# A change to a kernel

A Trainium2 kernel in raw Bass. Each change is traced through the code before it is run; then its result is given, and at the end why.

## The inputs

From the reference program:

~~~python
D_MODEL = 1024
BATCH = 1
SEQ = 1024
DEPTH = 2
SSM_HEADS = 16
SSM_HEAD_DIM = 64
SSM_INNER = SSM_HEADS * SSM_HEAD_DIM
SSM_GROUPS = 2
SSM_STATE = 128
SSM_CONV = 5
SSM_CHUNK = 128
SSM_XBC = SSM_INNER + 2 * SSM_GROUPS * SSM_STATE
POOL_WIDTH = D_MODEL
POOL_WINDOWS = (2, 4, 8, 16)
POOL_GROUP = POOL_WIDTH // len(POOL_WINDOWS)
EVEN_IN = SSM_INNER + SSM_XBC + 2 * SSM_HEADS + POOL_WIDTH
EVEN_MIX = SSM_INNER + POOL_WIDTH
ATT_HEADS = 8
ATT_HEAD_DIM = 64
ATT_BLOCK = 128
REL_BUCKETS = 32
REL_MAX_DIST = 128
FF = 2816
FF_CONV = 3
EPS = 1e-6
N_EVEN = (DEPTH + 1) // 2
N_ODD = DEPTH // 2
kernel_name = 'hybrid_ssd_pool_diffattn_encoder'
~~~

The reference program's inputs, by name, type and shape:

~~~text
x: float32 [1, 1024, 1024]
c: float32 [1, 1024]
norm_g: float32 [2, 4, 1024]
w_ada: float32 [2, 1024, 6144]
b_ada: float32 [2, 6144]
e_w_in: float32 [1, 1024, 3616]
e_conv_w: float32 [1, 5, 1536]
e_conv_b: float32 [1, 1536]
e_dt_bias: float32 [1, 2, 16]
e_a_log: float32 [1, 2, 16]
e_d_skip: float32 [1, 16]
e_ssm_norm: float32 [1, 1024]
e_pool_w: float32 [1, 4, 256, 256]
e_pool_scale: float32 [1, 1024]
e_w_out: float32 [1, 2048, 1024]
o_w_qkv: float32 [1, 1024, 3072]
o_lam_q1: float32 [1, 64]
o_lam_k1: float32 [1, 64]
o_lam_q2: float32 [1, 64]
o_lam_k2: float32 [1, 64]
o_subln: float32 [1, 128]
o_w_o: float32 [1, 1024, 1024]
rel_table: float32 [32, 8]
f_w_up: float32 [2, 1024, 5632]
f_conv_w: float32 [2, 3, 2816]
f_conv_b: float32 [2, 2816]
f_w_down: float32 [2, 2816, 1024]
~~~

## The kernel

This version passes the check below. Parts that the changes do not touch are left out, as marked.

~~~python
from contextlib import ExitStack
import numpy as np
import concourse.bass as bass
from concourse import mybir
P = 128
SEQ = 1024
D = 1024
KT = D // P
CH = SEQ // P
HALF = 512
SSM_HEADS, SSM_HEAD_DIM, SSM_GROUPS, SSM_STATE = 16, 64, 2, 128
HPG = SSM_HEADS // SSM_GROUPS
# ... lines 13 to 16 left out
EPS = 1e-6
LAM_INIT = 0.8 - 0.6 * float(np.exp(-0.3))
MASKED = -float(2 ** 100)
STRIP = 2048 - P
F32 = mybir.dt.float32
F32R = mybir.dt.float32r
ALU = mybir.AluOpType
ACT = mybir.ActivationFunctionType
ds = bass.ds
P_BADA, P_C, P_SSMN, P_PSC, P_SUBLN = 0, 96, 104, 112, 120
P_NG, P_CW = 0, 64
P_FCW, P_FCB, P_CB = 0, 66, 110
U_DT, U_U, U_XS, U_Z = 0, 1, 9, 21
# ... lines 30 to 38 stand in the diff
        base = (nc.sbuf_base + 31) // 32 * 32
        KB = 1024
        def at(name, kb, shape, dt=F32):
            return nc.alloc_sbuf_tensor_at(name, shape, dt, offset=base + int(kb * KB))
        def sem(name):
            return ctx.enter_context(nc.semaphore(name))
        X = at("x_res", 0, [P, KT, SEQ])
        Hh = at("h_hi", 32, [P, KT, SEQ], F32R)
        Hl = at("h_lo", 64, [P, KT, SEQ], F32R)
        w_raw = at("w_raw", 96, [P, 2, 1024])
        w_hi = at("w_hi", 104, [P, 2, 1024], F32R)
        w_lo = at("w_lo", 112, [P, 2, 1024], F32R)
        AR = 120
# ... lines 52 to 61 left out
        ada_w0 = at("ada_w_first", 32, [P, ADA_START // 2, 8, 512])
        CPW = 1028
        cp = at("conv_in", AR + 64, [P, 2, CPW])
        ca = at("conv_acc", AR + 72.25, [P, 2, SEQ])
        UPW = 1040
        up = at("pool_in", AR, [P, 2, UPW])
        ta = at("pool_a", AR + 8.25, [P, 2, UPW])
        tb = at("pool_b", AR + 16.5, [P, 2, UPW])
        pg = at("pool_g", AR + 25, [P, 2, SEQ])
        pool_w = at("pool_w", AR + 33, [P, 8, 256])
        edge = at("pool_edge", AR + 41, [P, 4, 16])
        dt_row = at("dt_rows", AR + 42, [P, SEQ])
        MS = AR + 82
        ident = at("ident", MS, [P, P])
        ones = at("ones", MS + 0.5, [P, P])
        par = at("params", MS + 1, [P, 4, P])
        mods = at("mods", MS + 3, [P, 96])
        coef = at("coef", MS + 3.375, [P, 8, 8])
        cs_c = at("silu_c", MS + 3.625, [P, 8])
        std = at("std", MS + 3.6875, [P, 8])
        rs = at("rstd", MS + 3.75, [P, 8])
        eps = at("eps", MS + 3.8125, [P, 8])
        lamv = at("lam_v", MS + 3.875, [P, 8])
# ... lines 85 to 90 stand in the diff
            return nc.dram_tensor(name, shape, F32, kind="Internal").ap()
        z_dram = scratch("z_scratch", [KT, P, SEQ])
        yp_dram = scratch("yp_scratch", [KT, P, SEQ])
        acc_dram = scratch("acc_scratch", [KT, P, SEQ])
        o_dram = scratch("o_scratch", [ATT_HEADS, P, SEQ])
        dt_dram = scratch("dt_scratch", [32, SEQ])
        f_dram = scratch("bias_scratch", [ATT_HEADS, 2048])
        skew_dram = scratch("skew_scratch", [ATT_HEADS, P, STRIP])
        s_phase = sem("phase_done")
        s_loaded = [sem("w_loaded0"), sem("w_loaded1")]
        s_hi, s_lo, s_used = sem("w_hi_done"), sem("w_lo_done"), sem("w_used")
        s_par, s_xin = sem("params_loaded"), [sem("x_loaded0"), sem("x_loaded1")]
        s_atl, s_lam, s_f, s_fc, s_fs, s_strip = (sem("att_tables_loaded"), sem("lambda_steps"), sem("bias_rows_done"),
                                                  sem("bias_rows_copied"), sem("bias_saved"), sem("strip_loaded"))
        s_lexp = sem("lambda_exp")
        s_ident = sem("pool_constants_done")
# ... lines 107 to 111 left out
        s_adaL, s_mods = [sem("ada_loaded0"), sem("ada_loaded1")], sem("mods_done")
        s_adaP, s_adaV, s_apc, s_avc = (sem("ada_batch_pool"), sem("ada_batch_dve"), sem("ada_step_pool"),
                                        sem("ada_step_dve"))
        s_red = sem("ada_part_summed")
# ... lines 116 to 125 left out
        s_yps = [sem("yp_saved0"), sem("yp_saved1")]
        s_dts = sem("dt_saved")
# ... lines 128 to 147 left out
        def gemm_tile(pe, u0, ps, nk=KT, cw=P, m=0, rh=None, rl=None, k_wait=None, ks=None):
            s = u0 % 2
            for k in ks or range(nk):
# ... lines 151 to 154 left out
                for n in range(2):
                    o, c = ps[:, n * HALF:(n + 1) * HALF], slice(n * HALF, (n + 1) * HALF)
                    pe.matmul(o, wh, rh[:, k, c], start=(k == 0), stop=False)
                    pe.matmul(o, wh, rl[:, k, c], start=False, stop=False)
                for n in range(2):
                    o, c = ps[:, n * HALF:(n + 1) * HALF], slice(n * HALF, (n + 1) * HALF)
# ... lines 161 to 178 left out
        def o_square_dve(dve, e, k):
# ... lines 180 to 182 left out
            dve.tensor_tensor(sq_sum[:], sq_sum[:], sq[:, k % 2], ALU.add).then_inc(s_addV, 1)
# ... lines 184 to 187 left out
        def add_squares(eng, e, dst, src, added):
            eng.wait_ge(s_sq, KT * e + max(dst, src) + 1)
            eng.tensor_tensor(O[:, dst], O[:, dst], O[:, src], ALU.add).then_inc(added, 1)
        def sums_pe(pe, tile, first=True, last=True):
            for c in range(CH):
                mm = pe.matmul(pM[:, 1, c:c + 1], tile[:, c * P:(c + 1) * P], ones[:, 0:1],
                               start=(first and c == 0), stop=last, skip_group_check=True)
            if last:
                mm.then_inc(s_squ, 1)
        def rows_slot(e):
            return int(e == 5)
        def rows_pe(pe, e):
            pe.wait_ge(s_rs, e + 1)
            for c in range(CH):
                last = pe.matmul(pM[:, rows_slot(e), c * P:(c + 1) * P], rs[:, c:c + 1].to_broadcast([P, P]), ident[:],
                                 start=True, stop=True)
            last.then_inc(s_R, 1)
        def std_act(act, e):
            act.wait_ge(s_squ, e + 1)
            act.activation(std[:, 0:8], pM[:, 1, 0:8], ACT.Sqrt, bias=eps[:, 0:1], scale=1.0 / D).then_inc(s_std, 1)
# ... lines 208 to 210 left out
        def scale_dve(dve, e, src, a):
            dve.wait_ge(s_R, e + 1)
            for k in range(KT):
                dve.scalar_tensor_tensor(O[:, k], src[:, k], a(k), pM[:, rows_slot(e)], ALU.mult, ALU.mult).then_inc(s_t1, 1)
# ... lines 215 to 220 left out
        def residual(who, eng, e, g):
# ... lines 222 to 237 left out
            elif who == "dve":
                rstd_dve(eng, e)
                for k in scale_dve(eng, e, O, g):
                    if k not in RES_POOL:
                        eng.wait_ge(s_t1, KT * e + k + 1)
                        eng.tensor_tensor(X[:, k], X[:, k], O[:, k], ALU.add).then_inc(s_resV, 1)
# ... lines 244 to 250 left out
            else:
                for k in RES_POOL:
                    eng.wait_ge(s_t1, KT * e + k + 1)
                    eng.tensor_tensor(X[:, k], X[:, k], O[:, k], ALU.add).then_inc(s_resP, 1)
                    if k == 0 and not last:
                        add_squares(eng, e + 1, 0, 1, s_addP)
        def norm(who, eng, e, src, a, b, between=None):
            between = between or (lambda eng: None)
            n = splits[e]
            def lo(k, done):
# ... lines 261 to 263 left out
                if b and who == "dve":
                    i = eng.scalar_tensor_tensor(Hl[:, k], O[:, k], b(k), Hh[:, k].bitcast(F32), ALU.add, ALU.subtract)
# ... lines 266 to 296 left out
        def normed(pe, e, also=None):
# ... lines 298 to 308 left out
        def mod_of(layer, which):
            return lambda k: mods[:, layer * 48 + which * 8 + k:layer * 48 + which * 8 + k + 1]
        def ada_owner(b):
            if b in ADA_POOL:
                return s_adaP, ADA_POOL.index(b) + 1
            if b < ADA_START:
                return s_adaV, ADA_DVE.index(b) + 1
            return s_adaV, len(ADA_DVE) + b - ADA_START + 1
        def ada_src(eng, b):
            if b < ADA_START:
                eng.wait_ge(s_adaF[b // 2], 16)
                return ada_w0[:, b // 2, :, (b % 2) * 256:(b % 2) * 256 + 256]
            eng.wait_ge(s_adaL[b % 2], 16 * ((b - ADA_START) // 2 + 1))
            return ada_w[:, b % 2]
        def ada_dve(dve, b):
            w = ada_src(dve, b)
            n = 7 * (ada_owner(b)[1] - 1)
            for k in range(KT):
                c = cs_c[:, k:k + 1]
                if k:
                    dve.wait_ge(s_avc, n + k)
                if k == KT - 1 and b >= 2:
                    dve.wait_ge(s_red, b - 1)
                if k == 0:
                    dve.tensor_scalar(w[:, 0], w[:, 0], c, None, ALU.mult).then_inc(s_avc, 1)
                elif k < KT - 1:
                    dve.scalar_tensor_tensor(w[:, 0], w[:, k], c, w[:, 0], ALU.mult, ALU.add).then_inc(s_avc, 1)
                else:
                    dve.scalar_tensor_tensor(ada_r[b % 2][:], w[:, k], c, w[:, 0], ALU.mult, ALU.add).then_inc(s_adaV, 1)
        def ada_pool(pool, b):
            w = ada_src(pool, b)
            n = 3 * (ada_owner(b)[1] - 1)
            c = cs_c[:].rearrange("p (k o) -> p k o", o=1).to_broadcast([P, KT, 256])
            pool.tensor_tensor(w, w, c, ALU.mult).then_inc(s_apc, 1)
            pool.wait_ge(s_apc, n + 1)
            pool.tensor_tensor(w[:, 0:4], w[:, 0:4], w[:, 4:8], ALU.add).then_inc(s_apc, 1)
            pool.wait_ge(s_apc, n + 2)
            pool.tensor_tensor(w[:, 0:2], w[:, 0:2], w[:, 2:4], ALU.add).then_inc(s_apc, 1)
            pool.wait_ge(s_apc, n + 3)
            if b == ADA_POOL[0]:
                pool.wait_ge(s_addV, KT - 1)
            if b >= 2:
                pool.wait_ge(s_red, b - 1)
# ... lines 352 to 357 stand in the diff
            last.then_inc(s_red, 1)
        def ada_load(sp, b):
            if b >= ADA_START + 2:
                sp.wait_ge(*ada_owner(b - 2))
            l, c = divmod(b * 256, 6 * D)
            sp.dma_start(ada_w[:, b % 2], unit_src(io["w_ada"][l], 0, 8, c, 256)).then_inc(s_adaL[b % 2], 16)
        w_in = io["e_w_in"][0]
        w_out = io["e_w_out"][0]
        def pool_tile(j):
            return 2 * (3 - j // 2) + j % 2
        def in_cols(u):
            if u < U_U:
                return 1024 + SSM_XBC + 32 - P
            if u < U_XS:
                return 1024 + SSM_XBC + 32 + pool_tile(u - U_U) * P
            if u < U_Z:
                return 1024 + (u - U_XS) * P
            return (u - U_Z) * P
        def ada_of(u):
            if u < U_U:
                return []
            if u < U_XS:
                return [ADA_START + 2 * (u - U_U), ADA_START + 2 * (u - U_U) + 1]
# ... lines 381 to 387 stand in the diff
            def prow(tile, r0, ap):
                nonlocal n_par
                sp.dma_start(rows[r0:r0 + ap.shape[0], tile, :], ap).then_inc(s_par, 16)
                n_par += 1
            prow(0, P_BADA, io["b_ada"].rearrange("l (r c) -> (l r) c", c=P))
            prow(0, P_C, io["c"].rearrange("a (r c) -> (a r) c", c=P))
            prow(0, P_SSMN, io["e_ssm_norm"].rearrange("a (r c) -> (a r) c", c=P))
            prow(0, P_PSC, io["e_pool_scale"].rearrange("a (r c) -> (a r) c", c=P))
            prow(0, P_SUBLN, io["o_subln"])
            prow(1, P_NG, io["norm_g"].rearrange("l j (r c) -> (l j r) c", c=P))
            prow(1, P_CW, io["e_conv_w"][0].rearrange("j (r c) -> (j r) c", c=P))
            prow(2, P_FCW, io["f_conv_w"][0].rearrange("j (r c) -> (j r) c", c=P))
            prow(2, P_FCB, io["f_conv_b"].rearrange("l (r c) -> (l r) c", c=P))
# ... lines 401 to 407 left out
            for n in range(2):
                sp.dma_start(xin[:, :, n * HALF:(n + 1) * HALF],
                             io["x"][0].rearrange("(c p) d -> p c d", p=P)[:, :, n * HALF:(n + 1) * HALF]
                             ).then_inc(s_xin[n], 16)
            for n in range(ADA_START // 2):
# ... lines 413 to 424 left out
            for u in range(0, U_OUTB):
                if u + 3 < U_OUTB:
                    load_unit(sp, u + 3, 0, unit_src(w_in, 0, 8, in_cols(u + 3), P))
                elif u + 3 < U_OUTB + 2:
                    load_unit(sp, u + 3, 0, unit_src(w_out, 8, 8, (u + 3 - U_OUTB) * P, P))
                for b in ada_of(u + 1) if u + 1 < U_OUTB else ():
                    ada_load(sp, b)
            stream_rest(sp)
        def stream_rest(sp):
# ... lines 434 to 437 left out
            pairs(U_OUTB + 2, 6, lambda j: unit_src(w_out, 8, 8, (j + 2) * P, P))
# ... lines 439 to 463 left out
                        src = unit_src(wu, 0, 8, (j % 2) * FF + (j // 2) * P + i * 512, P)
                    else:
                        src = unit_src(wd, i * 4, 4, (j - 8) * 256, 256)
                    sp.dma_start(w_raw[:, s, :].rearrange("p (k c) -> p k c", k=src.shape[1]), src
                                 ).then_inc(s_loaded[s], 16)
            for j in range(4):
                load_unit(sp, u0 + 60 + j, 0, unit_src(wu, 0, 8, (j % 2) * FF + (20 + j // 2) * P, P))
            for j in range(2):
                load_unit(sp, u0 + 64 + j, 0, unit_src(wd, 20, 2, j * 512, 512))
        def setup_pool(pool):
            pool.memset(ident[:], 0.0).then_inc(s_ident, 1)
            pool.memset(ones[:], 1.0).then_inc(s_ident, 1)
# ... lines 476 to 482 stand in the diff
            pool.dma_start(f_dram, frow[:]).then_inc(s_fs, 16)
            pool.wait_ge(s_cs, 1)
            for b in ADA_POOL:
                ada_pool(pool, b)
# ... lines 487 to 493 stand in the diff
            last.then_inc(s_parT, 1)
            pe.wait_ge(s_lam, 1)
            pe.matmul(pG[:, 0, 0:2], ones[0:64, :], lamv[0:64, 4:6], start=True, stop=True).then_inc(s_f, 1)
            pe.wait_ge(s_lexp, 1)
            pe.wait_ge(s_atl, 96)
            for n in range(4):
                pe.matmul(pG[0:8, n // 2, (n % 2) * HALF:(n % 2) * HALF + HALF], relt[:], onehot[:, n * HALF:(n + 1) * HALF],
                          start=True, stop=True).then_inc(s_f, 1)
            for j in range(KT):
                if j % 4 == 0:
                    pe.wait_ge(s_xin[j // 4], 16)
                if j < 2:
# ... lines 506 to 508 left out
                for c in range(CH):
                    last = pe.transpose(pG[:, j % 2, c * P:(c + 1) * P], xin[:, c, j * P:(j + 1) * P], ident[:])
# ... lines 511 to 516 left out
        def setup_act(act):
            act.wait_ge(s_parC, 4)
            act.activation(cs_c[:], par[:, 0, P_C:P_C + 8], ACT.Silu).then_inc(s_cs, 1)
# ... lines 520 to 522 left out
        def setup_dve(dve):
            dve.wait_ge(s_parT, 1)
            for t in range(4):
                dve.tensor_copy(par[:, t, 0:PR[t]], pM[:, 0, t * P:t * P + PR[t]]).then_inc(s_parC, 1)
# ... lines 527 to 530 left out
            dve.scalar_tensor_tensor(nlam[:, 0:1], nlam[:, 2:3], -LAM_INIT, nlam[:, 1:2], ALU.add, ALU.subtract
                                     ).then_inc(s_lam, 1)
            dve.wait_ge(s_parC, 4)
            dve.tensor_scalar(nlam[:, 4:5], par[:, 0, P_SUBLN:P_SUBLN + 1], 1.0 - LAM_INIT, None, ALU.mult
                              ).then_inc(s_lam, 1)
            for n in range(4):
                dve.wait_ge(s_f, n + 2)
                dve.tensor_scalar(frow[:, n * HALF:(n + 1) * HALF], pG[0:8, n // 2, (n % 2) * HALF:(n % 2) * HALF + HALF],
# ... lines 539 to 546 left out
            ada_dve(dve, ADA_DVE[0])
        def ada_direct_pe(pe, b):
            w = ada_src(pe, b)
            for m in range(2):
                for k in range(KT):
                    last = pe.matmul(pM[:, 1, 512 + 2 * b + m:513 + 2 * b + m], w[:, k, m * P:(m + 1) * P], cs_c[:, k:k + 1],
                                     start=(k == 0), stop=(k == KT - 1), skip_group_check=True)
            last.then_inc(s_red, 1)
        def ada_first_pe(pe):
            for b in range(2, ADA_START):
                if b in ADA_PE:
                    ada_direct_pe(pe, b)
                else:
                    ada_pe(pe, b)
# ... lines 561 to 563 left out
        def first_mods_dve(dve):
            ada_dve(dve, ADA_DVE[1])
            for u in range(2):
                split_lo(dve, u)
            ada_dve(dve, ADA_DVE[2])
            dve.wait_ge(s_red, ADA_START)
            dve.wait_ge(s_parC, 4)
            dve.tensor_tensor(mods[:, 0:16], pM[:, 1, 512:528], par[:, 0, 0:16], ALU.add).then_inc(s_mods, 1)
            dve.wait_ge(s_mods, 1)
            scale_coef(dve, 0, 0)
            dve.wait_ge(s_small, 1)
        def scale_coef(dve, layer, half):
            m = mods[:, layer * 48 + half * 24 + 8:layer * 48 + half * 24 + 16]
            g = par[:, 1, P_NG + layer * 32 + half * 16:P_NG + layer * 32 + half * 16 + 8]
            dve.scalar_tensor_tensor(coef[:, layer * 4 + half * 2], m, 1.0, g, ALU.add, ALU.mult).then_inc(s_small, 1)
        def gate_coef(dve, layer, half):
            m = mods[:, layer * 48 + half * 24 + 16:layer * 48 + half * 24 + 24]
            g = par[:, 1, P_NG + layer * 32 + half * 16 + 8:P_NG + layer * 32 + half * 16 + 16]
            dve.tensor_tensor(coef[:, layer * 4 + half * 2 + 1], m, g, ALU.mult).then_inc(s_small, 1)
# ... lines 583 to 585 left out
        def inproj_pe(pe):
            def unit(u, hook=None):
                pe.wait_ge(s_lo, u + 1)
                ev_in_wait(pe, u)
                gemm_tile(pe, u, pG[:, u % 2], rh=Hh, rl=Hl, k_wait=hook).then_inc(s_used, 1)
            def pool_product(n):
                pe.wait_ge(s_pg, 2 * (n + 1))
                g = 3 - n
                for m in range(2):
                    for n in range(2):
                        q = 4 * (3 - g) + 2 * m + n
                        if q >= 3:
                            pe.wait_ge(s_ype, q - 2)
                        for k in range(2):
                            last = pe.matmul(pM[:, (q % 3) // 2, (q % 3) % 2 * HALF:(q % 3) % 2 * HALF + HALF],
# ... lines 601 to 624 stand in the diff
            act.activation(dt_row[96:128, :], pG[96:128, 0, :], ACT.Copy).then_inc(s_evin[0], 1)
            split_hi(act, 2)
# ... lines 627 to 635 stand in the diff
            for j in range(8):
                u = U_U + j
                act.wait_ge(s_used, u + 1)
                split_hi(act, u + 2)
                if j >= 2:
                    act.wait_ge(s_pg, j - 1)
                act.activation(up[:, j % 2, 8:8 + SEQ], pG[:, u % 2], ACT.Copy).then_inc(s_evin[u % 2], 1)
                if u >= 3 and u % 2 == 1:
                    for q in range(4):
                        yp_evac(4 * ((u - 3) // 2) + q)
            for q in range(4):
# ... lines 647 to 652 stand in the diff
                act.wait_ge(s_used, u + 1)
                split_hi(act, u + 2)
                act.activation(cp[:, s, 2:2 + SEQ], pG[:, u % 2], ACT.Copy).then_inc(s_evin[u % 2], 1)
                act.wait_ge(s_evin[u % 2], u // 2 + 1)
# ... lines 657 to 663 stand in the diff
                    silu(j - 1)
            for j in range(8):
                u = U_Z + j
                s = j % 2
                act.wait_ge(s_used, u + 1)
                split_hi(act, u + 2)
                if j == 0:
                    silu(11)
                if j >= 2:
                    act.wait_ge(s_zs[s], 16 * (j // 2))
                act.activation(cp[:, s, 0:SEQ], pG[:, u % 2], ACT.Silu).then_inc(s_evin[u % 2], 1)
        def inproj_dve(dve):
            for s in range(2):
                dve.memset(up[:, s, 0:8], 0.0).then_inc(s_init, 1)
                dve.memset(up[:, s, 8 + SEQ:UPW], 0.0).then_inc(s_init, 1)
                dve.memset(cp[:, s, 0:2], 0.0).then_inc(s_init, 1)
                dve.memset(cp[:, s, 2 + SEQ:CPW], 0.0).then_inc(s_init, 1)
            dve.wait_ge(s_init, 8)
            split_lo(dve, 2)
            dve.wait_ge(s_pconst, 32)
            e = 0
            adds = 0
            for j in range(8):
                u, s, g = U_U + j, j % 2, 3 - j // 2
# ... lines 688 to 694 stand in the diff
                dve.tensor_tensor(w[:, s, SEQ:SEQ + 8], w[:, s, SEQ:SEQ + 8], edge[:, g, 8:16], ALU.mult
                                  ).then_inc(s_edge, 1)
                e += 2
                dve.wait_ge(s_edge, e)
                if j >= 2:
# ... lines 700 to 705 stand in the diff
                dve.wait_ge(s_tap, j + 1)
                for k in range(1, 5):
                    if k > 1:
                        dve.wait_ge(s_cch, 3 * j + k - 1)
                    dve.scalar_tensor_tensor(ca[:, s], cp[:, s, k:k + SEQ], par[:, 1, P_CW + k * 12 + j:P_CW + k * 12 + j + 1],
                                             ca[:, s], ALU.mult, ALU.add).then_inc(s_cch if k < 4 else s_conv, 1)
                for b in ada_of(u):
                    ada_dve(dve, b)
            for j in range(8):
                split_lo(dve, U_Z + j + 2)
# ... lines 716 to 728 stand in the diff
            pool.dma_start(dt_dram, dt_row[96:128, :]).then_inc(s_dts, 16)
            adds = 0
            for j in range(8):
                u, s, g = U_U + j, j % 2, 3 - j // 2
                pool.wait_ge(s_evin[u % 2], u // 2 + 1)
                if j >= 2:
                    pool.wait_ge(s_pg, j - 1)
                for lv, (src, dst, off, lo, hi) in enumerate(((up, ta, None, 1, 1040), (ta, tb, 1, 2, 1039),
                                                              (tb, ta, 2, 4, 1037), (ta, tb, 4, 8, 1032))[:g + 1]):
                    l, r = (lo - 1, lo) if off is None else (lo - off, lo + off)
                    n = hi - lo
                    if lv:
                        pool.wait_ge(s_win, adds)
                    pool.tensor_tensor(dst[:, s, lo:hi], src[:, s, l:l + n], src[:, s, r:r + n], ALU.add
                                       ).then_inc(s_win, 1)
                    adds += 1
                if u >= 3 and u % 2 == 1:
                    yp_save(pool, (u - 3) // 2)
            yp_save(pool, 3)
            for j in range(8):
                u = U_Z + j
                pool.wait_ge(s_evin[u % 2], u // 2 + 1)
                pool.dma_start(z_dram[j], cp[:, j % 2, 0:SEQ]).then_inc(s_zs[j % 2], 16)
            for s in range(2):
                pool.wait_ge(s_zs[s], 64)
                pool.wait_ge(s_yps[s], 64)
            pool.wait_ge(s_dts, 16)
# ... lines 756 to 762 stand in the diff
            for part, (k0, k1) in enumerate(((0, LOAD_A), (LOAD_A, n))):
                pool.dma_start(dst[:, k0:k1], dram[k0:k1].rearrange("k p s -> p k s")).then_inc(s_ypl[part], 16)
        s_oh, s_ol = sem("split_hi_done"), sem("split_lo_done")
        s_evb, s_accs = sem("outb_evacuated"), [sem("acc_saved0"), sem("acc_saved1")]
        def split_O_act(act, n):
            for k in range(KT):
                if k in (0, LOAD_A):
                    act.wait_ge(s_ypl[k > 0], 16 * (n + 1))
                act.activation(Hh[:, k], O[:, k], ACT.Copy).then_inc(s_oh, 1)
        def split_O_dve(dve, n):
            for k in range(KT):
                dve.wait_ge(s_oh, KT * n + k + 1)
                dve.tensor_tensor(Hl[:, k], O[:, k], Hh[:, k].bitcast(F32), ALU.subtract).then_inc(s_ol, 1)
        def gemm8_pe(pe, u0, ev, k_wait=None):
            def body(i, s):
                pe.wait_ge(s_lo, u0 + s + 1 + 2 * i)
                gemm_tile(pe, u0 + s, pG[:, s], rh=Hh, rl=Hl, k_wait=k_wait if i is first else None
                          ).then_inc(s_used, 1)
            first = 0
            body(first, 0)
            body(first, 1)
            with pe.Fori(1, 4) as i:
                for s in range(2):
                    pe.wait_ge(ev, s - 1 + 2 * i)
# ... lines 787 to 792 stand in the diff
            for j in range(8):
                act.wait_ge(s_used, U_OUTB + j + 1)
                if j >= 2:
                    act.wait_ge(s_accs[j % 2], 16 * (j // 2))
                act.activation(O[:, j % 2], pG[:, j % 2], ACT.Copy).then_inc(s_evb, 1)
                split_hi(act, U_OUTB + j + 2)
        def outb_dve(dve):
# ... lines 800 to 805 stand in the diff
                pool.wait_ge(s_evb, j + 1)
                pool.dma_start(acc_dram[j], O[:, j % 2]).then_inc(s_accs[j % 2], 16)
            for s in range(2):
                pool.wait_ge(s_accs[s], 64)
        xS = at("x_S", 32, [P, CH, 1024])
        yS = at("y_S", 64, [P, CH, 1024])
        BS = at("B_S", AR + 48, [P, CH, 256])
        Gm = at("G_scores", AR + 56, [P, 2, SEQ])
        tri = at("tri", AR + 64, [P, 2, P])
        mask = at("mask", AR + 65, [P, 2, P])
        maskR = at("mask_r", AR + 66, [P, 2, P], F32R)
        identR = at("ident_r", AR + 67, [P, P], F32R)
        T2 = at("cs_rows", AR + 68, [64, SEQ], F32R)
# ... lines 819 to 858 left out
        def ssd1_pool(pool):
# ... lines 860 to 883 left out
            pool.tensor_copy(identR[:], ident[:]).then_inc(s_sc, 1)
# ... lines 885 to 887 left out
        def ssd1_pe(pe):
            for c in range(CH):
# ... lines 890 to 892 left out
                for j in range(KT):
                    last = pe.transpose(pG[:, s, j * P:(j + 1) * P], xbc[:, j, c * P:(c + 1) * P], ident[:])
                last.then_inc(s_xst[s], 1)
                if c == 3:
                    pe.wait_ge(s_sdl, 64)
                    for cc in range(CH):
                        last = pe.transpose(pM[:, 0, cc * 32:(cc + 1) * 32], dtT[:, cc * P:(cc + 1) * P],
                                            ident[0:32, 0:32])
                    last.then_inc(s_bt, 1)
            pe.wait_ge(s_sp, 1)
            for c in range(CH):
                for g in range(2):
                    o = (c % 4) * 256 + g * P
                    last = pe.transpose(pM[:, c // 4, o:o + P], xbc[:, 8 + g, c * P:(c + 1) * P], ident[:])
# ... lines 907 to 915 left out
            for g in range(2):
                for c in range(CH):
                    cc = slice(c * P, (c + 1) * P)
                    last = pe.matmul(pM[:, g, cc], xbc[:, 8 + g, cc], xbc[:, 10 + g, cc], start=True, stop=True)
                last.then_inc(s_bt, 1)
            pe.wait_ge(s_csc, 2)
            for c in range(CH):
                last = pe.transpose(pG[0:32, 1, c * P:(c + 1) * P], csS[:, c], ident[:])
            last.then_inc(s_cs2, 1)
        def ssd1_act(act):
# ... lines 926 to 936 left out
            for g in range(2):
                act.wait_ge(s_bt, g + 3)
                act.activation(Gm[:, g], pM[:, g], ACT.Copy)
            act.wait_ge(s_cs2, 2)
            act.activation(T2[0:32, :], pG[0:32, 1], ACT.Copy).then_inc(s_T2h, 1)
        def ssd1_dve(dve):
# ... lines 943 to 950 left out
            then(dve.tensor_tensor(v3, pM[:, 0, 0:256].rearrange("p (c h) -> p c h", c=CH),
                                   dtb[:].rearrange("p (o h) -> p o h", o=1).to_broadcast([P, CH, 32]), ALU.add))
            then(dve.scalar_tensor_tensor(ax, v, -1.0, v, ALU.mult, ALU.max))
            dve.wait_ge(s_spe, 1)
            then(dve.tensor_scalar(d, e, 2.0, None, ALU.add))
# ... lines 956 to 959 left out
            for k in (13, 11, 9, 7, 5, 3):
                then(dve.scalar_tensor_tensor(p, p, 1.0 / k, z2, ALU.add, ALU.mult))
            then(dve.scalar_tensor_tensor(p, p, 1.0, z, ALU.add, ALU.mult))
            then(dve.tensor_scalar(r, v, 0.0, None, ALU.max))
            then(dve.scalar_tensor_tensor(dtS[:].rearrange("p c h -> p (c h)"), p, 2.0, r, ALU.mult, ALU.add))
# ... lines 965 to 969 left out
            for h in range(2):
                dve.tensor_copy(BS[:, 4 * h:4 * h + 4].rearrange("p c n -> p (c n)"), pM[:, h]).then_inc(s_bc, 1)
# ... lines 972 to 989 left out
        def diag_pe(pe):
            def y_of(h):
# ... lines 992 to 994 left out
                ps = pM[:, (h % 4) // 2, (h % 2) * HALF:(h % 2) * HALF + HALF]
# ... lines 996 to 999 left out
            for h in range(SSM_HEADS):
                for d in range(2):
# ... lines 1002 to 1004 left out
                    for n in range(2):
                        pe.matmul(pG[:, d, n * HALF:(n + 1) * HALF], selR[:, hd:hd + 1].to_broadcast([64, P]),
                                  T2[:, n * HALF:(n + 1) * HALF], start=True, stop=False)
                    for n in range(2):
                        o = pG[:, d, n * HALF:(n + 1) * HALF]
# ... lines 1010 to 1038 left out
        def diag_dve(dve):
            def evac(h):
                dve.wait_ge(s_y, h + 1)
                ps = pM[:, (h % 4) // 2, (h % 2) * HALF:(h % 2) * HALF + HALF].rearrange("p (c q) -> p c q", c=CH)
                dve.scalar_tensor_tensor(yS[:, :, h * 64:(h + 1) * 64], xS[:, :, h * 64:(h + 1) * 64],
                                         dskip[:, h:h + 1], ps, ALU.mult, ALU.add).then_inc(s_yev, 1)
            for h in range(SSM_HEADS):
# ... lines 1046 to 1052 left out
                dve.tensor_tensor(E_[:, h % 2, 1], E_[:, h % 2, 1], E_[:, h % 2, 0], ALU.add).then_inc(s_sum, 1)
# ... lines 1054 to 1063 left out
        def off_pe(pe):
            for t in range(CH):
                for d in range(2):
                    c = t if d == 0 else CH - 1 - t
                    if t >= 1:
# ... lines 1069 to 1071 left out
                        for g in range(2):
                            last = pe.matmul(pM[:, d, g * HALF:(g + 1) * HALF], xbc[:, 10 + g, c * P:(c + 1) * P],
                                             st[:, d, g * HALF:(g + 1) * HALF], start=True, stop=True)
                        last.then_inc(s_off[d], 1)
                    if t < CH - 1:
                        pe.wait_ge(s_xw[d], t + 1)
                        for g in range(2):
                            last = pe.matmul(pG[:, d, g * HALF:(g + 1) * HALF], BS[:, c, g * P:(g + 1) * P],
                                             xw[:, d, g * HALF:(g + 1) * HALF], start=True, stop=True)
                        last.then_inc(s_Sp[d], 1)
        def off_pool(pool):
            n = [0]
            def acc(t, d):
# ... lines 1085 to 1088 left out
                pool.tensor_tensor(yS[:, c], yS[:, c], tmp[:, d], ALU.add).then_inc(s_yacc, 1)
# ... lines 1090 to 1101 left out
        def off_dve(dve):
            for t in range(CH):
                for d in range(2):
                    c = t if d == 0 else CH - 1 - t
                    if t >= 1:
# ... lines 1107 to 1109 left out
                        dve.tensor_tensor(as_heads(tmp[:, d]), as_heads(pM[:, d]), heads_of(offE, c, d), ALU.mult
                                          ).then_inc(s_tmp[d], 1)
                    if 1 <= t < CH - 1:
# ... lines 1113 to 1117 left out
                        dve.tensor_tensor(st[:, d], st[:, d], pG[:, d], ALU.add).then_inc(s_st[d], 1)
# ... lines 1119 to 1125 left out
        def gate_pe(pe):
            for j in range(KT):
                if j >= 2:
                    pe.wait_ge(s_yz, j - 1)
                for c in range(CH):
                    last = pe.transpose(pG[:, j % 2, c * P:(c + 1) * P], yS[:, c, j * P:(j + 1) * P], ident[:])
# ... lines 1132 to 1152 left out
        def outa_dve(dve):
            dve.wait_ge(s_acl, 16)
            for j in range(8):
                dve.wait_ge(s_used, U_OUTA + j + 1)
                dve.tensor_tensor(O[:, j], pG[:, j % 2], acc_in[:, j], ALU.add).then_inc(s_eva, 1)
# ... lines 1158 to 1169 left out
        def ffn_pe(pe, L, u0):
# ... lines 1171 to 1179 left out
            def down(j, uu, i, nk, cw, base_t):
                nm = cw // P
                pe.wait_ge(s_lo, uu + 1 + 12 * i)
                for m in range(nm):
# ... lines 1184 to 1186 left out
                    last = gemm_tile(pe, uu, pM[:, t % 2], nk, cw, m, act_h, act_l, kw)
# ... lines 1188 to 1228 left out
        def ffn_dve(dve, L, u0):
# ... lines 1230 to 1234 left out
            def up(t, slot, uu, i):
                n = 22 * L + t
                cw = par[:, 2 + L, :]
# ... lines 1238 to 1240 left out
                dve.tensor_scalar(gc[:], gp[:, 0:SEQ], cw[:, ds(P_FCW + t + 4 * i, 1)],
                                  par[:, 2, ds(P_FCB + n + 4 * i, 1)], ALU.mult, ALU.add).then_inc(s_fch, 1)
                dve.wait_ge(s_fch, 2 * n + 1 + 8 * i)
                dve.scalar_tensor_tensor(gc[:], gp[:, 1:1 + SEQ], cw[:, ds(P_FCW + 22 + t + 4 * i, 1)], gc[:],
                                         ALU.mult, ALU.add).then_inc(s_fch, 1)
                dve.wait_ge(s_fch, 2 * n + 2 + 8 * i)
                dve.scalar_tensor_tensor(gc[:], gp[:, 2:2 + SEQ], cw[:, ds(P_FCW + 44 + t + 4 * i, 1)], gc[:],
                                         ALU.mult, ALU.add).then_inc(s_fconv, 1)
# ... lines 1249 to 1255 left out
            def down(j, uu, i, cw, base_t, base_dn, squares=False):
                nm = cw // P
                for m in range(nm):
# ... lines 1259 to 1264 left out
                    dve.tensor_tensor(O[:, t], O[:, t], pM[:, t % 2], ALU.add).then_inc(s_dev[t % 2], 1)
# ... lines 1266 to 1328 left out
        def bank(h, j, n):
            if h:
                return pG[:, 0, HALF:2 * HALF]
            return (pM[:, 0], pG[:, 0], pG[:, 1])[j][:, n * HALF:(n + 1) * HALF]
# ... lines 1333 to 1337 left out
        def att_pe(pe):
            last_T = [None]
            def mms(h, j, n, i0, i1):
                s = (U_ATT + 3 * h + j) % 2
                ps = bank(h, j, n)
                c = slice(n * HALF, (n + 1) * HALF)
                for i in range(i0, i1):
                    k, x = i // 3, i % 3
                    w = (w_hi, w_hi, w_lo)[x][:, s, k * P:(k + 1) * P]
                    mm = pe.matmul(ps, w, (Hh, Hl, Hh)[x][:, k, c], start=(i == 0), stop=(i == 23))
                if i1 == 24:
                    mm.then_inc(s_half if n == 0 else s_used, 1)
# ... lines 1350 to 1365 left out
            def scores(g):
# ... lines 1367 to 1371 left out
                for n in range(2):
                    for x, (q, k) in enumerate(((qh, kh), (ql, kh), (qh, kl))):
                        for m in range(2):
                            r = slice(64 * m, 64 * m + 64)
                            mm = pe.matmul(pM[:, m, n * HALF:(n + 1) * HALF], q[r, b * P:(b + 1) * P],
                                           k[r, n * HALF:(n + 1) * HALF], start=(x == 0), stop=(x == 2))
                            if n == 1 and x == 2:
                                mm.then_inc(s_qk, 1)
            def step(src, done, reader, value):
                if last_T[0]:
                    pe.wait_ge(*last_T[0])
                for c in range(CH):
                    mm = pe.transpose(pG[:, 1, c * P:(c + 1) * P], src(c), ident[:])
                mm.then_inc(done, 1)
                last_T[0] = (reader, value)
            def av(g):
# ... lines 1388 to 1393 left out
                for c in range(CH):
                    pe.matmul(o, aT[:, i, 0, c], v_hl[:, h % 2, c], start=(c == 0), stop=False, skip_group_check=True)
                    mm = pe.matmul(o[:, 0:P], aT[:, i, 1, c], v_hl[:, h % 2, c, 0], start=False, stop=(c == CH - 1),
                                   skip_group_check=True)
                mm.then_inc(s_av, 1)
# ... lines 1399 to 1435 left out
        def att_act(act):
            def kq_hi(h, j, n):
                group_done(act, h, j, n)
                c = slice(n * HALF, (n + 1) * HALF)
                act.activation(qk[h % 2][(2, 0)[j]][:, c], bank(h, j, n), ACT.Copy, scale=(1.0, -ATT_DH ** -0.5)[j]
                               ).then_inc(s_kqh, 1)
            def v_copy(h, n):
# ... lines 1443 to 1447 left out
                act.activation(v_t[:, n * HALF:(n + 1) * HALF], bank(h, 2, n), ACT.Copy).then_inc(s_vt, 1)
# ... lines 1449 to 1528 left out
        def att_dve(dve):
            def kq_lo(h, j, n):
                c = slice(n * HALF, (n + 1) * HALF)
# ... lines 1532 to 1535 left out
            def add_bias(g):
                h, b = g // CH, g % CH
                for m in range(2):
# ... lines 1539 to 1546 left out
                    dve.tensor_tensor_reduce(out=t, in0=pM[:, m],
                                             in1=strip[h % 2][:, (CH - 1 - b) * P:(CH - 1 - b) * P + SEQ], scale=1.0,
                                             scalar=3.0e38, op0=ALU.add, op1=ALU.min, accum_out=mn[:, g % 8, m:m + 1]
                                             ).then_inc(s_add, 1)
            def combine(g):
# ... lines 1552 to 1558 left out
                dve.scalar_tensor_tensor(E0[:, g % 3], E1[:, g % 2], ratio[:, s8, 0:1], E0[:, g % 3], ALU.mult, ALU.add
# ... lines 1560 to 1564 left out
            def o_sum(g):
# ... lines 1566 to 1569 left out
                dve.scalar_tensor_tensor(o_t[:, h % 2, b], pG[:, 0, 256 * i:256 * i + P], inv[:, g % 8, 0:1], o_p[:, i],
                                         ALU.mult, ALU.add).then_inc(s_on, 1)
# ... lines 1572 to 1640 left out
        LAST = ATT_HEADS - 1
        def wo_pe(pe):
            pe.wait_ge(s_add, 2 * NB)
            def unit(j, ks):
                if ks[0] == 0:
                    pe.wait_ge(s_lo, U_WO + j + 1)
                    if j >= 2:
                        pe.wait_ge(s_evo, j - 1)
                return gemm_tile(pe, U_WO + j, pM[:, j % 2], rh=Hh, rl=Hl, ks=ks,
                                 k_wait=(lambda k: pe.wait_ge(s_ol, KT + k + 1)) if j == 0 else None)
            unit(0, range(0, LAST))
            pe.wait_ge(s_of, ATT_HEADS)
            pe.wait_ge(s_aTl, NB)
            for c in range(CH):
                mm = pe.transpose(pG[:, 1, c * P:(c + 1) * P], o_t[:, LAST % 2, c], ident[:])
            mm.then_inc(s_oT, 1)
            unit(0, range(LAST, KT)).then_inc(s_used, 1)
            for j in range(1, 8):
                unit(j, range(KT)).then_inc(s_used, 1)
# ... lines 1660 to 1667 left out
        def wo_dve(dve):
# ... lines 1669 to 1671 left out
            for j in range(8):
                dve.wait_ge(s_used, U_WO + j + 1)
                dve.tensor_copy(O[:, j], pM[:, j % 2]).then_inc(s_evo, 1)
# ... lines 1675 to 1679 left out
        def out_pe(pe):
            for j in range(KT):
# ... lines 1682 to 1684 left out
                for c in range(CH):
                    last = pe.transpose(pG[:, j % 2, c * P:(c + 1) * P], X[:, j, c * P:(c + 1) * P], ident[:])
# ... lines 1687 to 1698 left out
        def program(who, e):
# ... lines 1700 to 1717 left out
            norm(who, e, 1, O, lambda k: par[:, 0, P_SSMN + k:P_SSMN + k + 1], None)
# ... lines 1719 to 1785 left out
~~~

## The check

Each version is built for the chip and then run in the instruction-level simulator with its race detector on. The run must end, and the outputs must be finite and agree with the reference within bounds. A version can fail by a data race, a semaphore race, a deadlock, NaN or inf, wrong values, a read of memory that it has not written, or a refusal by the build. The simulator fills memory that was never written with NaN and refuses most reads of bytes that still belong to an earlier tile.

## Change 1, to the kernel above

~~~diff
--- before.py
+++ after.py
@@ -30,9 +30,9 @@
 U_OUTB, U_OUTA = 29, 37
 U_FFN0, U_ATT, U_WO, U_FFN1 = 45, 111, 135, 143
 U_END = 209
-ADA_START, ADA_XS, ADA_Z, ADA_END = 8, 24, 32, 48
+ADA_START, ADA_XS, ADA_Z, ADA_END = 8, 24, 34, 48
 ADA_PE, ADA_POOL, ADA_DVE = (0, 1, 4), (2, 6), (3, 5, 7)
-ADA_IN_XS = (1, 1, 0, 1, 1, 0, 1, 1, 0, 1, 1, 0)
+ADA_IN_XS = (1, 1, 1, 1, 1, 0, 1, 1, 1, 1, 1, 0)
 def build(nc, io, out):
     ctx = ExitStack()
     with ctx:
@@ -85,6 +85,8 @@
         credit = at("credit", MS + 4, [P, 8])
         ada_r = [at("ada_part0", AR + 80.25, [P, 256]), at("ada_part1", MS + 4.25, [P, 256])]
         nlam = at("neg_lam", MS + 3.9375, [P, 8])
+        NR = ADA_END - ADA_START
+        pick = at("pick_row", MS + 5.25, [P, 2 * NR - 1])
         pG = ctx.enter_context(nc.psum_tensor("psum_gemm", [P, 2, 1024], F32))
         pM = ctx.enter_context(nc.psum_tensor("psum_misc", [P, 2, 1024], F32))
         def scratch(name, shape):
@@ -352,6 +354,11 @@
             pool.tensor_tensor(ada_r[b % 2][:], w[:, 0], w[:, 1], ALU.add).then_inc(s_adaP, 1)
         def ada_pe(pe, b):
             pe.wait_ge(*ada_owner(b))
+            if b >= ADA_START:
+                r = b - ADA_START
+                pe.matmul(pM[0:NR, 1, 512:768], pick[:, NR - 1 - r:2 * NR - 1 - r], ada_r[b % 2][:], start=(r == 0),
+                          stop=(r == NR - 1), skip_group_check=True).then_inc(s_red, 1)
+                return
             for m in range(2):
                 last = pe.matmul(pM[:, 1, 512 + 2 * b + m:513 + 2 * b + m], ada_r[b % 2][:, m * P:(m + 1) * P],
                                  ones[:, 0:1], start=True, stop=True)
@@ -381,7 +388,7 @@
             if u < U_Z:
                 b = ADA_XS + sum(ADA_IN_XS[:u - U_XS])
                 return list(range(b, b + ADA_IN_XS[u - U_XS]))
-            return [ADA_Z + 2 * (u - U_Z), ADA_Z + 2 * (u - U_Z) + 1]
+            return [ADA_Z + 2 * (u - U_Z), ADA_Z + 2 * (u - U_Z) + 1] if u < U_OUTB - 1 else []
         block = ctx.enter_context(nc.Block())
         def sp_program(sp):
             n_par = 0
@@ -476,7 +483,9 @@
             pool.memset(eps[:], EPS).then_inc(s_ident, 1)
             for n, first in enumerate((s_gev, s_vev, s_dev[0], s_dev[1])):
                 pool.memset(credit[:, n:n + 1], 0.0).then_inc(first, 1)
-            pool.wait_ge(s_ident, 1)
+            pool.memset(pick[:], 0.0).then_inc(s_ident, 1)
+            pool.wait_ge(s_ident, 4)
+            pool.memset(pick[:, NR - 1:NR], 1.0).then_inc(s_ident, 1)
             pool.affine_select(out=ident[:], in_=ident[:], compare_op=ALU.not_equal, fill=1.0, base=0,
                                pattern=[[-1, P]], channel_multiplier=1).then_inc(s_ident, 1)
             pool.wait_ge(s_fc, 4)
@@ -487,7 +496,7 @@
             pool.wait_ge(s_small, 1)
         PR = (121, 124, 122, 66)
         def setup_pe(pe):
-            pe.wait_ge(s_ident, 4)
+            pe.wait_ge(s_ident, 6)
             pe.wait_ge(s_par, 16 * 11)
             for t in range(4):
                 last = pe.transpose(pM[:, 0, t * P:t * P + PR[t]], rows[0:PR[t], t, :], ident[0:PR[t], 0:PR[t]])
@@ -601,24 +610,28 @@
                                              pool_w[:, 2 * g + k, m * P:(m + 1) * P],
                                              pg[:, k, n * HALF:(n + 1) * HALF], start=(k == 0), stop=(k == 1))
                         last.then_inc(s_ypm, 1)
-            def sums_of(u):
+            def hook_of(u):
                 def hook(k):
                     if k == 4:
-                        for b in ada_of(u):
+                        for b in ada_of(u - 2)[U_XS <= u - 2 < U_Z and 0 or 1:]:
+                            ada_pe(pe, b)
+                    if k == 5 and u == U_XS:
+                        pool_product(3)
+                    if k == 7 and not U_XS <= u - 1 < U_Z:
+                        for b in ada_of(u - 1)[:1]:
                             ada_pe(pe, b)
                 return hook
             pe.wait_ge(s_fc, 4)
             unit(0, hook=normed(pe, 0))
             for u in range(1, U_XS):
-                unit(u, hook=sums_of(u - 1))
+                unit(u, hook=hook_of(u))
                 if u == 3:
                     pe.wait_ge(s_pconst, 32)
                 if u >= 3 and u % 2 == 1:
                     pool_product((u - 3) // 2)
-            pool_product(3)
             for u in range(U_XS, U_OUTB):
-                unit(u, hook=sums_of(u - 1))
-            for b in ada_of(U_OUTB - 1):
+                unit(u, hook=hook_of(u))
+            for b in ada_of(U_OUTB - 2)[1:]:
                 ada_pe(pe, b)
         def inproj_act(act):
             act.wait_ge(s_used, 1)
@@ -627,9 +640,10 @@
             def yp_evac(q):
                 g, m, n = 3 - q // 4, (q // 2) % 2, q % 2
                 act.wait_ge(s_ypm, q + 1)
-                if q >= 4 and n == 0:
+                t = (ca, tb)[q >= 12]
+                if 4 <= q < 12 and n == 0:
                     act.wait_ge(s_yps[m], 16 * (q // 4))
-                act.activation(ca[:, m, n * HALF:(n + 1) * HALF],
+                act.activation(t[:, m, n * HALF:(n + 1) * HALF],
                                pM[:, (q % 3) // 2, (q % 3) % 2 * HALF:(q % 3) % 2 * HALF + HALF], ACT.Copy,
                                scale=par[:, 0, P_PSC + 2 * g + m:P_PSC + 2 * g + m + 1]).then_inc(s_ype, 1)
             act.wait_ge(s_init, 4)
@@ -647,6 +661,9 @@
                 yp_evac(12 + q)
             def silu(j):
                 act.wait_ge(s_conv, j + 1)
+                if j == 4:
+                    act.wait_ge(s_yps[0], 64)
+                    act.wait_ge(s_yps[1], 64)
                 act.activation(xbc[:, j], ca[:, j % 2], ACT.Silu).then_inc(s_silu, 1)
             for j in range(12):
                 u, s = U_XS + j, j % 2
@@ -657,7 +674,7 @@
                 if j >= 2:
                     act.wait_ge(s_silu, j - 1)
                 else:
-                    act.wait_ge(s_yps[s], 64)
+                    act.wait_ge(s_yps[s], 48)
                 act.activation(ca[:, s], cp[:, s, 0:SEQ], ACT.Identity, bias=par[:, 2, P_CB + j:P_CB + j + 1],
                                scale=par[:, 1, P_CW + j:P_CW + j + 1]).then_inc(s_tap, 1)
                 if j:
@@ -688,7 +705,7 @@
                 adds += g + 1
                 w = (ta, tb)[g % 2]
                 split_lo(dve, u + 2)
-                for b in ada_of(u):
+                for b in ada_of(u)[:1 if j >= 4 else 2]:
                     ada_dve(dve, b)
                 dve.wait_ge(s_win, adds)
                 dve.tensor_tensor(w[:, s, 8:16], w[:, s, 8:16], edge[:, g, 0:8], ALU.mult).then_inc(s_edge, 1)
@@ -700,6 +717,8 @@
                     dve.wait_ge(s_ypm, 4 * (j // 2))
                 dve.scalar_tensor_tensor(pg[:, s], w[:, s, 8:8 + SEQ], 1.0 / POOL_WINDOWS[g],
                                          up[:, s, 8:8 + SEQ], ALU.mult, ALU.subtract).then_inc(s_pg, 1)
+                for b in ada_of(u)[1 if j >= 4 else 2:]:
+                    ada_dve(dve, b)
             for j in range(12):
                 u, s = U_XS + j, j % 2
                 split_lo(dve, u + 2)
@@ -716,13 +735,7 @@
                 for b in ada_of(U_Z + j):
                     ada_dve(dve, b)
             dve.wait_ge(s_red, ADA_END)
-            dve.tensor_tensor(mods[:, 16:96], pM[:, 1, 528:608], par[:, 0, 16:96], ALU.add).then_inc(s_mods, 1)
-            dve.wait_ge(s_mods, 2)
-            for l in range(2):
-                for h in range(2):
-                    if (l, h) != (0, 0):
-                        scale_coef(dve, l, h)
-                    gate_coef(dve, l, h)
+            dve.tensor_copy(ada_r[1][0:NR, :], pM[0:NR, 1, 512:768]).then_inc(s_mods, 1)
         def inproj_pool(pool):
             pool.wait_ge(s_init, 8)
             pool.wait_ge(s_evin[0], 1)
@@ -756,7 +769,7 @@
         def yp_save(pool, n):
             for m in range(2):
                 pool.wait_ge(s_ype, 4 * n + 2 * m + 2)
-                pool.dma_start(yp_dram[2 * (3 - n) + m], ca[:, m]).then_inc(s_yps[m], 16)
+                pool.dma_start(yp_dram[2 * (3 - n) + m], (ca, tb)[n == 3][:, m, 0:SEQ]).then_inc(s_yps[m], 16)
         s_ypl = [sem("o_loaded_first"), sem("o_loaded_rest")]
         LOAD_A = 3
         def load_tiles(pool, dst, dram, n=KT):
@@ -787,6 +800,10 @@
                     body(i, s)
         def outb_pe(pe):
             gemm8_pe(pe, U_OUTB, s_evb, lambda k: pe.wait_ge(s_ol, k + 1))
+            pe.wait_ge(s_mods, 2)
+            for m in range(2):
+                mm = pe.transpose(pM[:, 0, m * NR:(m + 1) * NR], ada_r[1][0:NR, m * P:(m + 1) * P], ident[0:NR, 0:NR])
+            mm.then_inc(s_red, 1)
         def outb_act(act):
             split_O_act(act, 0)
             act.wait_ge(s_ol, KT)
@@ -800,6 +817,16 @@
             split_O_dve(dve, 0)
             for j in range(8):
                 split_lo(dve, U_OUTB + j + 2)
+            dve.wait_ge(s_red, ADA_END + 1)
+            for m in range(2):
+                dve.tensor_tensor(mods[:, 16:96].rearrange("p (r m) -> p r m", m=2)[:, :, m], pM[:, 0, m * NR:(m + 1) * NR],
+                                  par[:, 0, 16:96].rearrange("p (r m) -> p r m", m=2)[:, :, m], ALU.add).then_inc(s_mods, 1)
+            dve.wait_ge(s_mods, 4)
+            for l in range(2):
+                for h in range(2):
+                    if (l, h) != (0, 0):
+                        scale_coef(dve, l, h)
+                    gate_coef(dve, l, h)
         def outb_pool(pool):
             load_tiles(pool, O, yp_dram)
             for j in range(8):
~~~

### Trace

1. The hunks, in order.
 - Constants: ADA_Z 32 to 34, and ADA_IN_XS has two more ones in its printed tuple.
 - `pick`, fp32 [P, 2*NR-1], at MS+5.25 KB, with NR = 40.
 - `ada_pe`: for b >= 8, one matmul into pM[0:40, 1, 512:768], one `s_red` step.
 - `ada_of`: the last z unit gets no batch.
 - Setup: `pick` memset twice, `s_ident` thresholds 4 and 6.
 - `hook_of` replaces `sums_of`; `pool_product(3)` moves inside unit U_XS.
 - `yp_evac`, `silu`, tap and `yp_save`: the last pool group goes through `tb`, and the `s_yps` waits move.
 - `inproj_dve`: batches split around the `s_pg` product; the tail copies pM rows into ada_r[1].
 - `outb_pe` / `outb_dve`: two transposes into pM[:, 0], then mods and the coefficients.

2. Batch numbering. Units 1 to 8 give 8 + 2*(u-1) and the next, so 8..23. The tuple (1,1,1,1,1,0,1,1,1,1,1,0) sums to 10, so units 9..20 give 24..33. Units 21..27 give 34 + 2*(u-21) and the next, so 34..47; unit 28 gives none. All 40 batches are named once, which agrees with ADA_END = 48.

3. `pick` space and contents. 79 fp32 are 316 bytes at MS + 5376, directly after ada_r[1], which ends at MS+5.25 KB. The end is 202*1024 + 5376 + 316 = 212540 bytes above `base`. The Trainium skill gives about 208 KiB usable after the DMA scratch, so a few hundred bytes remain on that reading; `nc.sbuf_base` itself is not printed. The memset of `pick` is the fourth `s_ident` step after ident, ones and eps, so `wait_ge(s_ident, 4)` covers it before column 39 is set to 1. The affine_select makes 6, which PE awaits. The old total was 4, so the count agrees.

4. The new matmul. For r = 0 the stationary slice is pick[:, 39:79], whose one is at column 0; for r = 39 it is pick[:, 0:40], with the one at column 39. Row r of the output therefore gets the column sums of batch r, and the other rows add zero. `start` is true only for r = 0, so later rows accumulate in the bank. Does another matmul clear that bank in between? It is the fourth bank of pM; `pool_product` uses pM[:, 0] and pM[:, 1, 0:512] for q%3 = 0, 1, 2, so it stays away. The early sums in 512:528 are read by `first_mods_dve`, which waits `s_mods` before DVE goes on to batch 8. No fault there.

5. Which PE hook issues which batch. At k == 4 the line is `for b in ada_of(u - 2)[U_XS <= u - 2 < U_Z and 0 or 1:]`. The slice start parses as `(cond and 0) or 1`. With cond true, `cond and 0` is 0, which is falsy, so the whole is 1. With cond false it is also 1. The start is thus 1 for every u.
 At k == 7 the line is guarded by `if k == 7 and not U_XS <= u - 1 < U_Z`, then takes `ada_of(u - 1)[:1]`.

6. First trips of the hooks. Unit 1: ada_of(-1) and ada_of(0) are empty. Unit 2, k = 7: batch 8. Unit 3, k = 4: batch 9; k = 7: batch 10. On DVE, j = 0 does 8 (needs s_red 7) and 9 (needs 8); j = 1 does 10 (needs 9, from unit 2) and 11 (needs 10, from unit 3 at k = 4). Unit 3 needs `s_lo` 4, given by split_lo(3) in j = 0. `pool_product(0)` after unit 3 needs s_pg 2, given in j = 1 after batch 11. No cycle here.
 For j = 4, batch 16 needs s_red 15 (batch 14, unit 5 at k = 7), the `s_pg` product follows, then 17 needs s_red 16 (batch 15, unit 6 at k = 4). This progresses.
 For j = 7, batch 22 needs s_red 21 (batch 20, unit 8 at k = 7), and `pool_product(3)` in unit 9 at k = 5 needs s_pg 8, which comes after it. Batch 23 needs s_red 22 (batch 21, unit 9 at k = 4). Also fine.

7. Units 9 to 21. Unit 9, k = 7: u-1 = 8 is outside the XS range, so batch 22 is summed. Unit 10, k = 4: ada_of(8)[1:] is batch 23; k = 7: u-1 = 9 is inside XS, so nothing. s_red is now 24.
 Unit 11, k = 4: ada_of(9) is [24], and [24][1:] is empty; k = 7 is barred. Unit 12: [25][1:] is empty. The same holds through unit 22, since each XS unit names at most one batch. Does any other line sum 24..33? The loop after the units takes `ada_of(U_OUTB - 2)[1:]`, batch 47 only, and `ada_first_pe` stops at ADA_START. No printed line does.

8. The DVE side. In the XS loop each trip runs split_lo(u + 2), the taps, then `ada_dve` for ada_of(u). The guard is `if k == KT - 1 and b >= 2: dve.wait_ge(s_red, b - 1)`. Unit 9: batch 24 needs 23, met. Unit 10: batch 25 needs 24, met by batch 23. Unit 11: batch 26 needs 25. The next PE increment of `s_red` would be batch 34 at unit 22.

9. Can PE reach unit 22? The last split_lo DVE issued before batch 26 is split_lo(13). `unit(u)` begins with `pe.wait_ge(s_lo, u + 1)`; unit 13 runs, unit 14 needs s_lo 15, which needs split_lo(14) in the DVE trip of unit 12. DVE is held at batch 26 before it. Batch 34 on PE would also wait for `s_adaV` = 3 + 27 = 30, again from DVE. So PE waits on DVE and DVE on PE, whatever the timing.

10. Remaining places, briefly. `tb` in yp_evac for q >= 12: its last window use is g = 1, and PE waited s_pg 8 before that product, so the reads are done. silu(4), the first to write xbc at j = 4, waits 64 on both `s_yps`; these come from yp_save on Pool, which does not depend on it. The tap wait of 48 covers three saves of `ca`. In `outb_pe`, s_mods 2 is the DVE copy. `ident` is a [0:40] square for a 40-row input, giving [P, 40], which fits. These are reached only after the stall.

11. Weighing. The tight space total rests on an unprinted base, and the new accumulation group is clean. The slice that is always 1 leaves batches 24..33 unsummed on every schedule, and the first consequence is the stall of DVE at batch 26 with s_red at 24. The forecast is that the run never ends: a deadlock.

Verdict before the run: it deadlocks (chance of passing: 2 in 100).

### Result

The version failed with a semaphore race.

~~~text
SemaphoreRace: Activation (I-10435) waits for semaphore $158 yp_saved0 >= 48, which can be met by Pool (I-16437) (incremented it to 48) and also by Pool (I-16444) (incremented it to 64): on hardware the wait may pass after either.
~~~

## Trying a fix

Activation's tap wait in unit U_XS asks `yp_saved0` for 48, counting three saves. Pool's fourth save raises it to 64. The change removed the wait for 48 from `yp_evac` for q >= 12 and put that evacuation before the tap wait, so `s_ype` releases `yp_save(pool, 3)` with nothing ordering its increments after the tap wait or after the third save's. Program order on Pool does not order DMA completions. A repair can supply one ordering: a Pool wait for 48 before each fourth save does so for both `s_yps`, and leaves Activation's new waits alone. Trace steps 5 to 9 also hold: `and 0 or 1` is always 1, leaving batches 24..33 unsummed, a stall behind this race; a conditional expression gives the meant 0.

~~~diff
--- before.py
+++ after.py
@@ -614,5 +614,5 @@
                 def hook(k):
                     if k == 4:
-                        for b in ada_of(u - 2)[U_XS <= u - 2 < U_Z and 0 or 1:]:
+                        for b in ada_of(u - 2)[0 if U_XS <= u - 2 < U_Z else 1:]:
                             ada_pe(pe, b)
                     if k == 5 and u == U_XS:
@@ -770,4 +770,6 @@
             for m in range(2):
                 pool.wait_ge(s_ype, 4 * n + 2 * m + 2)
+                if n == 3:
+                    pool.wait_ge(s_yps[m], 48)
                 pool.dma_start(yp_dram[2 * (3 - n) + m], (ca, tb)[n == 3][:, m, 0:SEQ]).then_inc(s_yps[m], 16)
         s_ypl = [sem("o_loaded_first"), sem("o_loaded_rest")]
~~~

The fourth increment now follows the three that the tap wait counts, on both semaphores, and those three saves need nothing later from Pool. With the slice at 0, unit 11 sums batch 24 and unit 21 sums batch 33; each DVE batch finds `s_red` at b-1 without needing a later split, and the total reaches 48. Risks are the unprinted SBUF base and left-out readers of `mods`, `coef` or pM[:, 0]. A pass is likelier than not. Chance of passing: 78 in 100.

The patched version passed the check.

The patched version passed, so the run bears out both edits together; neither was tested alone, and the version was not run on a chip. The patch cures the fault. It gives up the overlap of saves n = 2 and n = 3 of each half; a separate semaphore for save 3 would keep it. One clause of the try is false: "put that evacuation before the tap wait". `yp_evac(12 + q)` already stood there; the change lowered the tap wait from 64 to 48.

## Why change 1 failed

The deciding rule, in the Trainium skill's DMA page: engines finish a DMA independently, so with two DMAs in flight on one semaphore the later one's early steps can fill the earlier one's count. A threshold below the final total needs later DMAs ordered after the wait or after the counted increments.

Before the change, q = 12 and 14 waited for 48, so save n = 3 of each half started after save n = 2 had landed, and the tap wait of 64 was the final total. Without them the tap could overwrite `ca[:, 0]` while save n = 2 still reads it. By the skill's measured case of two in-flight DMAs sharing a semaphore, a run on a chip could go wrong: wrong rows in `yp_dram` on some runs (not run).

The second fault, found by reading, has its own rule: `cond and 0 or 1` can never give 0, because 0 is falsy.

The trace in hindsight. Step 10 went wrong: "The tap wait of 48 covers three saves of `ca`." It took a count as proof of which DMAs had landed. The printed `.then_inc(s_yps[m], 16)` still served n = 3, and the diff removed the q >= 12 wait that had kept saves 2 and 3 apart; both were visible beforehand. Step 10 also set these places aside as "reached only after the stall", which is false for `yp_evac` and the first taps: the tap for j = 0 belongs to unit 9, while DVE stalls at batch 26 in its trip for unit 11.

The deadlock of steps 5 to 9 holds on recount, but no message shows it, and the patched version mended it in the same try. Step 11 ranked it first without asking whether an earlier wait on ACT was ambiguous.

To carry over. When a change lowers a DMA semaphore threshold below its final total, or redirects a buffer and drops its wait, check that every later DMA on that semaphore is ordered after the wait or after the increments that the wait counts.
